# Gated attention output: PE transposes replaced by VectorE block transposes and a DRAM round trip on the Pool queue

A Trainium2 kernel in raw Bass, reviewed for correctness before it was run.

## The reference

~~~python
import math
import jax, jax.numpy as jnp
from jax import lax
import numpy as np
D_MODEL = 2048
BATCH = 1
SEQ = 256
DEPTH = 1
HEAD_DIM = 128
A_HEADS = 8
A_WIDTH = A_HEADS * HEAD_DIM
IDX_HEADS = 16
IDX_DIM = 64
TOPK_MAX = 256
B_HEADS = 4
B_WIDTH = B_HEADS * 2 * HEAD_DIM
Q_BLOCK = 128
ROPE_THETA = 10000.0
NORM_EPS = 1e-6
SUBLN_EPS = 1e-5
SPLIT_SIZES = (
    A_WIDTH, A_WIDTH, A_WIDTH, A_WIDTH,
    IDX_HEADS * IDX_DIM, IDX_DIM, IDX_HEADS,
    B_WIDTH, B_WIDTH, B_WIDTH, B_WIDTH,
    D_MODEL, D_MODEL,
)
IN_COLS = sum(SPLIT_SIZES)
kernel_name = 'hybrid_dsa_diffattn_gated_merge'
def rms_norm(x, gain, eps=NORM_EPS):
    xf = x.astype(jnp.float32)
    y = xf * lax.rsqrt(jnp.mean(xf * xf, axis=-1, keepdims=True) + eps)
    return (y * gain.astype(jnp.float32)).astype(x.dtype)
def rope_tables(positions, dim):
    inv_freq = ROPE_THETA ** (-jnp.arange(0, dim, 2, dtype=jnp.float32) / dim)
    ang = positions.astype(jnp.float32)[..., None] * inv_freq
    return jnp.cos(ang), jnp.sin(ang)
def apply_rope(x, cos, sin):
    shape = cos.shape[:2] + (1,) * (x.ndim - 3) + cos.shape[-1:]
    c = cos.reshape(shape).astype(x.dtype)
    s = sin.reshape(shape).astype(x.dtype)
    x1, x2 = jnp.split(x, 2, axis=-1)
    return jnp.concatenate([x1 * c - x2 * s, x2 * c + x1 * s], axis=-1)
def setup_inputs(seed: int = 0) -> dict:
    key = jax.random.key(seed)
    ks = jax.random.split(key, 16)
    f32 = jnp.float32
    x = jax.random.normal(ks[0], (BATCH, SEQ, D_MODEL), f32)
    positions = jnp.broadcast_to(jnp.arange(SEQ, dtype=jnp.int32), (BATCH, SEQ))
    norm_gain = 1.0 + 0.02 * jax.random.normal(ks[1], (DEPTH, D_MODEL), f32)
    w_in = jax.random.normal(ks[2], (DEPTH, D_MODEL, IN_COLS), f32) * D_MODEL ** -0.5
    a_q_gain = 1.0 + 0.02 * jax.random.normal(ks[3], (DEPTH, HEAD_DIM), f32)
    a_k_gain = 1.0 + 0.02 * jax.random.normal(ks[4], (DEPTH, HEAD_DIM), f32)
    b_q_gain = 1.0 + 0.02 * jax.random.normal(ks[5], (DEPTH, HEAD_DIM), f32)
    b_k_gain = 1.0 + 0.02 * jax.random.normal(ks[6], (DEPTH, HEAD_DIM), f32)
    lambda_q1 = 0.1 * jax.random.normal(ks[7], (DEPTH, HEAD_DIM), f32)
    lambda_k1 = 0.1 * jax.random.normal(ks[8], (DEPTH, HEAD_DIM), f32)
    lambda_q2 = 0.1 * jax.random.normal(ks[9], (DEPTH, HEAD_DIM), f32)
    lambda_k2 = 0.1 * jax.random.normal(ks[10], (DEPTH, HEAD_DIM), f32)
    b_subln_gain = 1.0 + 0.02 * jax.random.normal(ks[11], (DEPTH, 2 * HEAD_DIM), f32)
    w_o_a = jax.random.normal(ks[12], (DEPTH, A_WIDTH, D_MODEL), f32) * A_WIDTH ** -0.5
    w_o_b = jax.random.normal(ks[13], (DEPTH, B_WIDTH, D_MODEL), f32) * B_WIDTH ** -0.5
    w_out = jax.random.normal(ks[14], (DEPTH, D_MODEL, D_MODEL), f32) * D_MODEL ** -0.5
    return {'x': x, 'positions': positions, 'norm_gain': norm_gain, 'w_in': w_in,
            'a_q_gain': a_q_gain, 'a_k_gain': a_k_gain, 'b_q_gain': b_q_gain, 'b_k_gain': b_k_gain,
            'lambda_q1': lambda_q1, 'lambda_k1': lambda_k1, 'lambda_q2': lambda_q2, 'lambda_k2': lambda_k2,
            'b_subln_gain': b_subln_gain, 'w_o_a': w_o_a, 'w_o_b': w_o_b, 'w_out': w_out}
def reference(x, positions, norm_gain, w_in, a_q_gain, a_k_gain, b_q_gain, b_k_gain,
              lambda_q1, lambda_k1, lambda_q2, lambda_k2, b_subln_gain, w_o_a, w_o_b, w_out):
    B, S, _ = x.shape
    nb = S // Q_BLOCK
    topk = min(TOPK_MAX, S // 4)
    offsets = np.cumsum(SPLIT_SIZES)[:-1].tolist()
    cos_h, sin_h = rope_tables(positions, HEAD_DIM)
    cos_i, sin_i = rope_tables(positions, IDX_DIM)
    key_idx = jnp.arange(S)
    q_idx_blocks = jnp.arange(S).reshape(nb, Q_BLOCK)
    def to_blocks(t):
        return jnp.swapaxes(t.reshape((B, nb, Q_BLOCK) + t.shape[2:]), 0, 1)
    def from_blocks(t):
        return jnp.swapaxes(t, 0, 1).reshape((B, S) + t.shape[3:])
    for l in range(DEPTH):
        h = rms_norm(x, norm_gain[l])
        proj = jnp.einsum('bsd,dn->bsn', h, w_in[l])
        (qa, ka, va, ga, qi, ki, wi, qb, kb, vb, gb, ma, mb) = jnp.split(proj, offsets, axis=-1)
        qa = apply_rope(rms_norm(qa.reshape(B, S, A_HEADS, HEAD_DIM), a_q_gain[l]), cos_h, sin_h)
        ka = apply_rope(rms_norm(ka.reshape(B, S, A_HEADS, HEAD_DIM), a_k_gain[l]), cos_h, sin_h)
        va = va.reshape(B, S, A_HEADS, HEAD_DIM)
        qi = apply_rope(qi.reshape(B, S, IDX_HEADS, IDX_DIM), cos_i, sin_i)
        ki = apply_rope(ki, cos_i, sin_i)
        wi = wi * (IDX_HEADS ** -0.5 * IDX_DIM ** -0.5)
        def a_block(args):
            qa_b, qi_b, wi_b, t_b = args
            rel = jax.nn.relu(jnp.einsum('bqhd,bsd->bqhs', qi_b, ki).astype(jnp.float32))
            score = jnp.einsum('bqhs,bqh->bqs', rel, wi_b.astype(jnp.float32))
            causal = key_idx[None, :] <= t_b[:, None]
            score = jnp.where(causal[None], score, -jnp.inf)
            _, sel = lax.top_k(score, topk)
            k_sel = jax.vmap(lambda kk, ii: kk[ii])(ka, sel)
            v_sel = jax.vmap(lambda vv, ii: vv[ii])(va, sel)
            s = jnp.einsum('bqhd,bqkhd->bqhk', qa_b, k_sel).astype(jnp.float32) * HEAD_DIM ** -0.5
            valid = (sel <= t_b[None, :, None])[:, :, None, :]
            p = jax.nn.softmax(jnp.where(valid, s, -jnp.inf), axis=-1)
            return jnp.einsum('bqhk,bqkhd->bqhd', p.astype(v_sel.dtype), v_sel)
        oa = lax.map(a_block, (to_blocks(qa), to_blocks(qi), to_blocks(wi), q_idx_blocks))
        oa = from_blocks(oa).reshape(B, S, A_WIDTH)
        lambda_init = 0.8 - 0.6 * math.exp(-0.3 * l)
        lam = (jnp.exp(jnp.sum(lambda_q1[l].astype(jnp.float32) * lambda_k1[l].astype(jnp.float32)))
               - jnp.exp(jnp.sum(lambda_q2[l].astype(jnp.float32) * lambda_k2[l].astype(jnp.float32)))
               + lambda_init)
        qb = apply_rope(rms_norm(qb.reshape(B, S, B_HEADS, 2, HEAD_DIM), b_q_gain[l]), cos_h, sin_h)
        kb = apply_rope(rms_norm(kb.reshape(B, S, B_HEADS, 2, HEAD_DIM), b_k_gain[l]), cos_h, sin_h)
        vb = vb.reshape(B, S, B_HEADS, 2 * HEAD_DIM)
        def b_block(args):
            q_b, t_b = args
            s = jnp.einsum('bqhcd,bshcd->bhcqs', q_b, kb).astype(jnp.float32) * HEAD_DIM ** -0.5
            causal = key_idx[None, :] <= t_b[:, None]
            p = jax.nn.softmax(jnp.where(causal[None, None, None], s, -jnp.inf), axis=-1)
            attn = p[:, :, 0] - lam * p[:, :, 1]
            return jnp.einsum('bhqs,bshe->bqhe', attn.astype(vb.dtype), vb)
        ob = from_blocks(lax.map(b_block, (to_blocks(qb), q_idx_blocks)))
        ob = (rms_norm(ob, b_subln_gain[l], SUBLN_EPS) * (1.0 - lambda_init)).reshape(B, S, B_WIDTH)
        ya = jnp.einsum('bsc,cd->bsd', oa * jax.nn.silu(ga), w_o_a[l])
        yb = jnp.einsum('bsc,cd->bsd', ob * jax.nn.silu(gb), w_o_b[l])
        merged = jax.nn.sigmoid(ma) * ya + jax.nn.sigmoid(mb) * yb
        x = x + jnp.einsum('bsd,de->bse', merged, w_out[l])
    return x
_drawn_inputs = setup_inputs
def setup_inputs(seed=0):
    import zlib
    import numpy as np
    out = dict(_drawn_inputs(seed))
    spreads = {}
    factors = {'norm_gain': 4.18,
     'a_q_gain': 8.0,
     'a_k_gain': 8.0,
     'b_q_gain': 8.0,
     'b_k_gain': 8.0,
     'lambda_k1': 57.728,
     'lambda_q2': 7.039,
     'lambda_k2': 4.773,
     'b_subln_gain': 27.199,
     'lambda_q1': 8.0}
    for name, (base, spread) in spreads.items():
        noise = np.random.default_rng([zlib.crc32(name.encode()), seed]).standard_normal(out[name].shape)
        drawn = base * np.exp(spread * noise) if base else spread * noise
        out[name] = __import__('jax').numpy.asarray(drawn.astype(out[name].dtype))
    for name, factor in factors.items():
        out[name] = (out[name] * factor).astype(out[name].dtype)
    return out
~~~

## The kernel before

This version passed the check below.

Parts that the change does not touch are left out, as marked.

~~~python
from contextlib import ExitStack
import concourse.bass as bass
from concourse import mybir
from concourse.alu_op_type import AluOpType as ALU
ACT = mybir.ActivationFunctionType
F32 = mybir.dt.float32
F32R = mybir.dt.float32r
I32 = mybir.dt.int32
P = 128
D = 2048
S = 256
LAST_PIECES = ((0, slice(0, 512)), (1, slice(0, 256)), (1, slice(256, 512)))
RT = S // P
KT = D // P
HD = 128
IDX_HEADS, IDX_DIM = 16, 64
TOPK = S // 4
A_HEADS, B_HEADS = 8, 4
NORM_EPS, SUBLN_EPS = 1e-6, 1e-5
LAMBDA_INIT = 0.2
SCALE = HD ** -0.5
IDX_SCALE = IDX_HEADS ** -0.5 * IDX_DIM ** -0.5
CW = 512
BLOCK = 32
X_CUTS = (0, 1, 2, 4, 6, 8, 10, 12, 14, 16)
X_FRONT = KT + HD // 2
EARLY = 3
X_OWN_AFTER = ((1, 3), (1, 5), (1, 7), (2, 1))
CK = 8
RING = 4
WARM_UP = 9
KIWI = IDX_DIM + IDX_HEADS
IDX_W = (384, 384, 256 + KIWI)
IDX_BLOCKS = tuple(w // P for w in IDX_W)
A_W = A_HEADS * HD
COL = {}
# ... lines 37 to 40 left out
    _at += _width
IN_COLS = _at
C_QK, C_V, C_G, C_M = 3, 11, 15, 19
C_O = 27
U_O = C_O * CK
U_W = U_O + 8 * 4
U_END = U_W + 4 * CK
C_INDEX = C_V + 1
U_TOPK = (C_INDEX + 4) * CK
U_A = U_TOPK + CK
U_B = U_A + 4 * A_HEADS
U_OGT = U_B + 8 * B_HEADS
assert U_OGT + 16 == U_O
NEG = -1.0e30
MARK = -3.0e38
TWO_PI_1 = 6.28125
TWO_PI_2 = 0.0019350051879882812
TWO_PI_3 = 3.0199159819e-07
ROUND = 12582912.0
PI_BELOW = 3.1415925
HALF_PI = 1.5707963267948966
FIRST_UNITS = ((0, 0), (1, 0), (0, 1), (1, 1)) + tuple((c, i) for c in range(2) for i in range(2, CK))
FIRST_END = CK + 2
assert IDX_W[0] == IDX_W[1]
def chunk_end(c):
    return FIRST_END if isinstance(c, int) and c == 0 else c * CK + CK
def chunk_width(c):
    return IDX_W[c] if c < C_QK else CW
INDEX_CHUNKS = (C_INDEX, C_INDEX + 2)
def index_head(c, i):
    if not C_INDEX <= c < C_INDEX + 4:
        return None
    at = (c - C_INDEX) % 2 * CK + i
    h = at - 1 if at <= 4 else at // 2 + 1 if at % 2 == 0 else None
# ... lines 75 to 83 left out
def build_layer(nc, x, x_columns, positions, w_in, a_q_gain, a_k_gain, b_q_gain, b_k_gain,
# ... lines 85 to 87 left out
    with ExitStack() as ctx:
# ... lines 89 to 98 left out
        def sem(name):
            return ctx.enter_context(nc.semaphore(name))
# ... lines 101 to 111 left out
        QI, QA, KA, QB, KB = 0, 8, 16, 24, 32
# ... lines 113 to 123 left out
        K_LO, Q_LO, K_FIRST = slice(0, S), slice(S, S + P), slice(S + P, CW)
# ... lines 125 to 144 left out
        roped = sb("roped", [P, RT, CW])
        roped_r = sb("roped_r", [P, RT, CW], F32R, at=roped_at)
        swapped_at = place[0]
        swapped = sb("swapped", [P, RT, CW])
        swapped_r = sb("swapped_r", [P, RT, CW], F32R, at=swapped_at)
        turned_home = nc.dram_tensor("turned", (P, RT * CW), F32, kind="Internal").ap()
        turned_rows = turned_home.rearrange("(q j) (c n) -> c j q n", j=BLOCK, c=P // BLOCK)
        def blocks_of(t):
            return t[:, :, :].rearrange("p r (b c i) -> p c (r b) i", c=P // BLOCK, i=BLOCK)
        landing = v[:, 0, A_W:2 * A_W]
        def columns_of(r):
            return landing.rearrange("p (q r a b i) -> p r a b q i", q=P // BLOCK, r=RT, a=2, i=BLOCK)[:, r]
        def by_blocks(t):
            return t.rearrange("p a b (q i) -> p a b q i", i=BLOCK)
        QB_COLS = 3 * P
        work_flat = [stage[:, :, :].rearrange("p r n -> p (r n)"),
                     roped[:, :, :].rearrange("p r n -> p (r n)"),
                     swapped[:, :, :].rearrange("p r n -> p (r n)")]
        masked = [work_flat[0][:, i * QB_COLS:(i + 1) * QB_COLS] for i in range(2)]
        probs = [work_flat[1][:, i * QB_COLS:(i + 1) * QB_COLS] for i in range(2)]
        probs_r = [roped_r[:, :, :].rearrange("p r n -> p (r n)")[:, i * QB_COLS:(i + 1) * QB_COLS] for i in range(2)]
        probsT = [work_flat[2][:, i * QB_COLS:(i + 1) * QB_COLS] for i in range(2)]
        pT_hi = [swapped_r[:, :, :].rearrange("p r n -> p (r n)")[:, i * QB_COLS:(i + 1) * QB_COLS] for i in range(2)]
        rel = masked + probs
        score = sb("score", [P, QB_COLS])
# ... lines 170 to 173 left out
        ki_hi = sb("ki_hi", [P, S], F32R)
        ki_lo, ki_first = g_r[:, 1, S:2 * S], g[:, 1, 2 * S:2 * S + P]
        qi_lo = g_r[:, 1, 2 * S + P:2 * S + 9 * P].rearrange("p (b s) -> p b s", s=P)
        w_idx = sb("w_idx", [P, RT, IDX_HEADS])
# ... lines 178 to 206 left out
        ps = ctx.enter_context(nc.psum_tensor("ps", [P, 8, CW], F32))
# ... lines 208 to 222 left out
        chunk_out, tail_out = sem("chunk_out"), sem("tail_out")
        split_T, split_hi, split_lo = sem("split_T"), sem("split_hi"), sem("split_lo")
        reduced, sin_ready = sem("reduced"), sem("sin_ready")
        index_tables_ready, tables_ready = sem("index_tables_ready"), sem("tables_ready")
        lam_sums, lam_exps = sem("lam_sums"), sem("lam_exps")
        x_squares, rstd_ready = sem("x_squares"), sem("rstd_ready")
        h_squares, r_h_ready, rope_done = sem("h_squares"), sem("r_h_ready"), sem("rope_done")
        qk_turned, turned_kept, turned_back = sem("qk_turned"), sem("turned_kept"), sem("turned_back")
        qk_transposed, qkT_ready, qk_lo_ready = sem("qk_transposed"), sem("qkT_ready"), sem("qk_lo_ready")
        idx_scores, idx_relu, idx_added = sem("idx_scores"), sem("idx_relu"), sem("idx_added")
        scores, neg_max_ready, probs_ready = sem("scores"), sem("neg_max_ready"), sem("probs_ready")
        probsT_psum, probsT_ready, heads_psum, og_ready = (sem("probsT_psum"), sem("probsT_ready"),
                                                           sem("heads_psum"), sem("og_ready"))
        mixed = sem("mixed")
        vb_hi_ready, vb_lo_ready, pT_lo_ready = sem("vb_hi_ready"), sem("vb_lo_ready"), sem("pT_lo_ready")
        o_squares, r_o_ready = sem("o_squares"), sem("r_o_ready")
        gates_ready = sem("gates_ready")
        merged = sem("merged")
        last_pieces, rest_added = sem("last_pieces"), sem("rest_added")
        dve_wrote = sem("dve_wrote")
        block = ctx.enter_context(nc.Block())
        @block.sync
        def _(sp):
            def load_x(j):
                at = slice(X_FRONT + X_CUTS[j] * S, X_FRONT + X_CUTS[j + 1] * S)
                sp.dma_start(xt[:, at], x_columns[:, at]).then_inc(x_landed[j], 16)
            def load_x_own(part):
# ... lines 250 to 257 left out
            def load(slot, u, weights, k0, col, width=CW):
                if not isinstance(u, int) or u >= RING:
                    sp.wait_ge(lo_ready, u - (RING - 1))
                src = weights[0][k0 * P:(k0 + 2) * P, bass.ds(col, width)].rearrange("(k p) n -> p k n", p=P)
                sp.dma_start(raw[:, slot, :, 0:width], src).then_inc(raw_landed[slot], 16)
            def load_chunk(c, col, width=CW):
                for i in range(CK):
# ... lines 265 to 285 left out
            for c, col in ((2, COL["qi"] + IDX_W[0] + IDX_W[1]),):
                for i in range(CK):
# ... lines 288 to 290 left out
                    for to, row in rows[i:i + 1] if c == 2 and i < CK - 1 else rows[i:] if c == 2 else ():
                        sp.dma_start(to, row[0].partition_broadcast(P)).then_inc(consts_landed, 16)
            with sp.Fori(0, 2) as branch:
                with sp.Fori(0, 4) as n:
# ... lines 295 to 304 left out
            load_projections(0)
            sp.wait_ge(split_lo, 16)
            sp.dma_start(g[:, :, :], x_rows).then_inc(res_landed, 16)
            with sp.Fori(1, 4) as n:
# ... lines 309 to 324 left out
        def _(pool):
            nc.gpsimd.memset(ident[:, :], 0.0).then_inc(pool_wrote, 1)
            nc.gpsimd.memset(bias_b[:, :], 0.0).then_inc(pool_wrote, 1)
            nc.gpsimd.memset(half[:, :], -0.5).then_inc(pool_wrote, 1)
            pool.wait_ge(pool_wrote, 3)
            nc.gpsimd.affine_select(out=ident[:, :], in_=ident[:, :], compare_op=ALU.not_equal, fill=1.0,
                                    base=0, pattern=[[-1, P]], channel_multiplier=1).then_inc(ident_made, 1)
            pool.wait_ge(ident_made, 1)
            nc.gpsimd.tensor_copy(ident_r[:, :], ident[:, :]).then_inc(ident_ready, 1)
            for start in (0, 2 * P):
# ... lines 335 to 342 left out
            def settle():
                pool.wait_ge(pool_wrote, wrote[0])
            tt, ts = nc.gpsimd.tensor_tensor, nc.gpsimd.tensor_scalar
            def root(out, mean, total, n, width, eps):
                mark(ts(mean, total, 1.0 / n, eps, ALU.mult, ALU.add))
                settle()
                return tt(out, mean, half[:, 0:width], ALU.pow)
            pool.wait_ge(x_landed[0], 16)
            pool.wait_ge(phases_landed, 16)
            mark(nc.gpsimd.tensor_copy(pos_f[:, :], pos_i[:, :]))
            settle()
# ... lines 354 to 369 left out
            settle()
            tt(absr, turns, red1, ALU.subtract).then_inc(reduced, 1)
            pool.wait_ge(sin_ready, 2)
            mark(ts(nsin_t, sin_t, -1.0, None, ALU.mult))
            settle()
            rows = [[t[:, r * 64:(r + 1) * 64] for t in (cos_t, nsin_t, sin_t)] for r in range(RT)]
            for r, (c_r, *s_r) in enumerate(rows):
                for b in range(2):
                    half_b = slice(b * 32, b * 32 + 32)
                    nc.gpsimd.tensor_copy(tab_ci[:, r, half_b], c_r[:, 0:64:2]).then_inc(index_tables_ready, 1)
                    nc.gpsimd.tensor_copy(tab_si[:, r, half_b], s_r[b][:, 0:64:2]).then_inc(index_tables_ready, 1)
            pool.wait_ge(x_squares, 1)
            root(rstd, ms_x, ss_x, D, RT, NORM_EPS).then_inc(rstd_ready, 1)
            half_shape = [P, 4, HD // 2]
            pool.wait_ge(consts_landed, 9 * 16)
            for r, (c_r, *s_r) in enumerate(rows):
                for b in range(2):
# ... lines 387 to 392 left out
            for n in range(8):
                pool.wait_ge(h_squares, n + 1)
                root(r_h, ms_h, ss_h, HD, 8, NORM_EPS).then_inc(r_h_ready, 1)
                pool.wait_ge(qk_turned, n + 1)
                pool.dma_start(turned_home, swapped[:, :, :].rearrange("p r n -> p (r n)")).then_inc(turned_kept, 16)
                pool.wait_ge(turned_kept, 16 * n + 16)
                if n == 0:
                    pool.wait_ge(lam_sums, 1)
                    pool.wait_ge(qk_transposed, C_QK)
                else:
                    pool.wait_ge(qk_lo_ready, C_QK + n)
                for c in range(P // BLOCK):
                    to = landing[c * BLOCK:(c + 1) * BLOCK, :]
                    pool.dma_start(to.rearrange("j (q n) -> j q n", q=P // BLOCK), turned_rows[c]).then_inc(turned_back, 16)
            for h in range(B_HEADS):
                pool.wait_ge(o_squares, h + 1)
                root(r_o, ms_o, ss_o, 2 * HD, RT, SUBLN_EPS).then_inc(r_o_ready, 1)
        @block.tensor
        def _(pe):
            mm = nc.tensor.matmul
            def unit(u, slot, k0, s_hi, s_lo, bank, first, last, width=CW):
                w_hi, w_lo = (t[:, slot, :, 0:width] for t in (hi, lo))
                pe.wait_ge(lo_ready, u + 1)
                order = [(j, r) for j in range(2) for r in range(RT)]
                for j, r in order:
                    a_hi = s_hi[:, k0 + j, r * P:(r + 1) * P]
                    a_lo = s_lo[:, k0 + j, r * P:(r + 1) * P]
                    o = ps[:, bank + r, 0:width]
                    mm(o, a_hi, w_hi[:, j], start=first and j == 0, stop=False)
                    mm(o, a_hi, w_lo[:, j], start=False, stop=False)
                    ins = mm(o, a_lo, w_hi[:, j], start=False, stop=j == 1 and last)
                ins.then_inc(unit_done, 1)
            def early_unit(u):
                c, unit_k = FIRST_UNITS[u]
                def products(stationary, moving, j, first=False, last=False):
                    for r in range(RT):
                        ins = mm(ps[:, chunk_bank(c) + r, 0:IDX_W[0]], stationary[:, 2 * unit_k + j, r * P:(r + 1) * P],
                                 moving[:, u % RING, j, 0:IDX_W[0]], start=first, stop=last)
                    return ins
                for j in range(2):
                    pe.wait_ge(hi_first if j == 0 and u < EARLY else hi_ready, u + 1)
                    pe.wait_ge(x_hi_first if j == 0 and u == 0 else split_hi, unit_k + 1)
                    products(hT_hi, hi, j, first=unit_k == 0 and j == 0)
                    pe.wait_ge(x_lo_first if j == 0 and u == 0 else split_lo, unit_k + 1)
                    products(hT_lo, hi, j)
                for j in range(2):
# ... lines 439 to 446 left out
            def transpose_roped(n, blocks):
# ... lines 448 to 458 left out
                ins.then_inc(qk_transposed, 1)
            def transpose_step(rows, bank):
                for b in range(2):
                    for r in range(RT):
                        o = ps[:, bank, b * S + r * P:b * S + (r + 1) * P]
                        ins = nc.tensor.transpose(o.bitcast(F32R), rows(b, r), ident_r[:, :])
                ins.then_inc(split_T, 1)
            def warm_up(count):
                for _ in range(count):
# ... lines 468 to 509 left out
            def qk_scores(t, q_block, k_block, bank):
# ... lines 511 to 514 left out
                mm(o, of_map(t, Q_LO, m_r), qk_hi[:, k_block, :], start=False, stop=True).then_inc(scores, 1)
            def transpose_probs(src, head):
                for b in range(3):
                    ins = nc.tensor.transpose(ps[:, T0 + head % 2, b * P:(b + 1) * P].bitcast(F32R),
                                              src[:, b * P:(b + 1) * P], ident_r[:, :])
                ins.then_inc(probsT_psum, 1)
            def weighted_values(pT, bank, col, width):
# ... lines 522 to 524 left out
                mm(o[:, width:2 * width], pT[:, 2 * P:3 * P], v[:, 1, col:col + width],
                   start=False, stop=True).then_inc(heads_psum, 1)
            def split_values(hi_T, col):
                width, o = 2 * HD, ps[:, S0, :]
                for t, keys in enumerate(((0,), (0, 1))):
                    for n, r in enumerate(keys):
# ... lines 531 to 534 left out
                        ins = mm(to, pT_lo[:, at], vb_hi[:, r, cols], start=False, stop=r == keys[-1])
                ins.then_inc(heads_psum, 1)
            for c in range(C_V, C_O):
                for i in range(CK):
# ... lines 539 to 541 left out
                    if c - 1 in INDEX_CHUNKS and i == 0:
                        pe.wait_ge(idx_relu, 8 * INDEX_CHUNKS.index(c - 1) + 4)
                    if U_A <= u < U_B:
                        h, step = divmod(u - U_A, 4)
                        if step == 0:
# ... lines 547 to 550 left out
                            else:
                                pe.wait_ge(og_ready, h - 1)
                            qk_scores(h, QA + h, KA + h, S0 + h % 2)
                        if step == 2:
                            pe.wait_ge(probs_ready, h + 1)
                            transpose_probs(probs_r[h % 2], h)
                        if step == 3:
                            pe.wait_ge(probsT_ready, h + 1)
                            weighted_values(probsT[h % 2], S0 + h % 2, h * HD, HD)
                    if U_B <= u < U_OGT:
                        h, step = divmod(u - U_B, 8)
                        if step == 0:
                            pe.wait_ge(og_ready, A_HEADS + h)
                            for n in range(2):
                                qk_scores(A_HEADS + 2 * h + n, QB + 2 * h + n, KB + 2 * h + n, S0 + n)
                        if step == 4:
                            pe.wait_ge(mixed, h + 1)
                            transpose_probs(probs_r[0], h)
                        if step == 5:
                            if h == 0:
                                pe.wait_ge(vb_lo_ready, 2)
                            pe.wait_ge(pT_lo_ready, h + 1)
                            split_values(pT_hi[h % 2], 2 * h * HD)
                    if u >= U_OGT and i % 4 == 0:
                        pe.wait_ge(og_ready, A_HEADS + B_HEADS)
                        first = (u - U_OGT) // 2
                        if first >= 2:
                            pe.wait_ge(split_lo, 8 + first)
                        for n in (first, first + 1):
                            transpose_step(lambda b, r: g_r[:, r, (2 * n + b) * P:(2 * n + b + 1) * P], T0 + n % 2)
                    w_in_unit(c, i, chunk_bank(c))
            def merged_steps(n):
                pe.wait_ge(merged, n + 1)
                pe.wait_ge(split_lo, n * 2 + 16)
                for half in range(2):
                    transpose_step(lambda b, r: stage_r[:, r, (2 * half + b) * P:(2 * half + b + 1) * P], T0 + half)
            def projections(n):
                for branch in range(2):
                    for i in range(4):
                        first = isinstance(n, int)
                        if not first and branch == 0 and i == 2:
                            merged_steps(n - 1)
                        if i == 0 and first:
                            pe.wait_ge(chunk_out, C_O - 1 + branch)
                            pe.wait_ge(split_lo, 8 + 4 * (branch + 1))
                        if i == 0 and not first:
                            pe.wait_ge(tail_out, n * 2 + (branch - 1))
                        unit(n * 8 + (U_O + 4 * branch + i), i, 8 * branch + 2 * i, ogT_hi, ogT_lo, 2 * branch,
                             i == 0, i == 3)
            def row_products(i, r, stop):
# ... lines 601 to 630 left out
            for n in range(4):
                for i in range(CK):
# ... lines 633 to 635 left out
                        pe.wait_ge(tail_out, 6 + n + 1)
                    if n == 0 and i in (0, 6, 7):
                        pe.wait_ge(split_lo, {0: 22, 6: 23, 7: 24}[i])
                    if n < 3 or i < CK - RING:
                        unit(U_W + CK * n + i, i % RING, 2 * i, hT_hi, hT_lo, 2 * (n % 2), i == 0, i == CK - 1)
            last_units()
        @block.scalar
        def _(act):
            activation = nc.scalar.activation
            at = slice(0, X_FRONT + X_CUTS[1] * S)
            act.dma_start(xt[:, at], x_columns[:, at]).then_inc(x_landed[0], 16)
            def split_hi_step(t, dst, k0, bank):
                act.wait_ge(split_T, t - 7)
                activation(dst[:, bass.ds(k0, 2), :], ps[:, bank, :].rearrange("p (k s) -> p k s", k=2),
                           ACT.Copy).then_inc(split_hi, 1)
            def x_hi(t):
                for j in range(len(X_CUTS) - 1):
                    if X_CUTS[j] == 2 * t:
                        act.wait_ge(x_landed[j], 16)
                for k in (2 * t, 2 * t + 1):
                    ins = activation(hT_hi[:, k, :], x_tile(k), ACT.Copy, scale=gainT[:, k:k + 1])
                ins.then_inc(split_hi, 1)
            def early_hi(u, j):
                act.wait_ge((raw_first[u], raw_landed[u])[j], 16)
                activation(hi[:, u, j, 0:IDX_W[0]], raw[:, u, j, 0:IDX_W[0]],
                           ACT.Copy).then_inc((hi_first, hi_ready)[j], 1)
            def make_hi(u, slot, turn, width=CW):
                act.wait_ge(raw_landed[slot], turn * 16 + 16)
                if not isinstance(u, int) or u >= RING:
                    act.wait_ge(unit_done, u - (RING - 1))
                activation(hi[:, slot, :, 0:width], raw[:, slot, :, 0:width], ACT.Copy).then_inc(hi_ready, 1)
            def make_hi_ahead(c, i):
                width = chunk_width(c + (i + RING) // CK) if isinstance(c, int) else CW
                make_hi(c * CK + (i + RING), i % RING, c * 2 + (i // RING + 1), width)
            def chunk_to(c, dst, func=ACT.Copy, bank=None, width=CW):
                bank = chunk_bank(c) if bank is None else bank
                act.wait_ge(unit_done, chunk_end(c))
                for r in range(RT):
                    own = isinstance(c, int) and c < C_QK
# ... lines 675 to 698 left out
            def qkT_out(n):
                act.wait_ge(turned_back, 64 * (n - C_QK) + 64)
                if (n - C_QK) // 2 % 2 == 0:
                    activation(by_blocks(of_blocks(n, slice(P, S), qk_hi)), columns_of(1), ACT.Copy)
                    activation(by_blocks(of_blocks(n, slice(0, P), qkT)), columns_of(0),
                               ACT.Copy).then_inc(qkT_ready, 1)
                else:
                    for r in range(RT):
                        activation(by_blocks(of_blocks(n, slice(r * P, (r + 1) * P), qk_hi)), columns_of(r), ACT.Copy)
                    activation(by_blocks(of_four(n, K_FIRST, m)), columns_of(0), ACT.Copy).then_inc(qkT_ready, 1)
            def index_T_out(n):
                act.wait_ge(qk_transposed, n + 1)
# ... lines 711 to 720 left out
            act.wait_ge(x_landed[1], 16)
            activation(hT_hi[:, 1, :], x_tile(1), ACT.Copy, scale=gainT[:, 1:2]).then_inc(split_hi, 1)
            early_hi(0, 1)
            for u in range(1, FIRST_END):
# ... lines 725 to 774 left out
            def probsT_out(head, buf):
                act.wait_ge(probsT_psum, head + 1)
                activation(probsT[buf] if head < A_HEADS else pT_hi[buf], ps[:, T0 + buf, 0:QB_COLS], ACT.Copy).then_inc(probsT_ready, 1)
            for c in range(C_V, C_O):
                for i in range(CK):
# ... lines 780 to 805 left out
                    if c == U_TOPK // CK and i in (2, 4):
                        at = slice((i - 2) // 2 * CW, i // 2 * CW)
                        act.wait_ge(chunk_out, C_G)
                        activation(vb_hi[:, :, at], v[:, :, A_W:2 * A_W][:, :, at], ACT.Copy).then_inc(vb_hi_ready, 1)
                    if U_A <= u < U_B:
                        h, step = divmod(u - U_A, 4)
                        if step == 0:
                            exps(h, h % 2, h % 2)
                        if step == 2:
                            probsT_out(h, h % 2)
                    if U_B <= u < U_OGT:
                        h, step = divmod(u - U_B, 8)
                        if u == U_B:
                            act.wait_ge(lam_sums, 1)
                            activation(lam_e, lam_s, ACT.Exp).then_inc(lam_exps, 1)
                        if step == 0:
                            for n in range(2):
                                exps(A_HEADS + 2 * h + n, n, n)
                        if step == 3:
                            probsT_out(A_HEADS + h, h % 2)
                        if step == 5:
                            act.wait_ge(heads_psum, A_HEADS + h + 1)
                            for t in range(RT):
                                ins = activation(masked[t][:, 0:2 * HD], ps[:, S0, t * 2 * HD:(t + 1) * 2 * HD],
                                                 ACT.Square, scale=inv_p[:, t:t + 1], accum_out=ss_o[:, t:t + 1])
                            ins.then_inc(o_squares, 1)
                    if u >= U_OGT and i % 2 == 0:
                        n = (u - U_OGT) // 2
                        split_hi_step(8 + n, ogT_hi, 2 * n, T0 + n % 2)
                        if n >= 1 and n <= 6:
                            act.wait_ge(chunk_out, C_M + n)
                            part = m[:, :, (n - 1) * CW:n * CW]
                            activation(part, part, ACT.Sigmoid).then_inc(gates_ready, 1)
                    make_hi_ahead(c, i)
            def merged_hi(n, half):
                t = n * 2 + half
                split_hi_step(t + 16, hT_hi, t * 2, T0 + half)
            def tail_hi_ahead(n, i):
                make_hi(n * 8 + (U_O + i + RING), i % RING, n * 2 + (U_O // RING + i // RING + 1))
            chunk_to(C_O - 1, lambda r: m[:, r, 7 * CW:8 * CW], ACT.Sigmoid)
            for i in range(8):
                tail_hi_ahead(0, i)
# ... lines 848 to 861 left out
        def _(dve):
# ... lines 863 to 867 left out
            def settle():
                dve.wait_ge(dve_wrote, wrote[0])
            def split_lo_step(t, dst, src_hi, k0, bank):
                dve.wait_ge(split_hi, t + 1)
                tt(dst[:, bass.ds(k0, 2), :], ps[:, bank, :].rearrange("p (k s) -> p k s", k=2),
                   src_hi[:, bass.ds(k0, 2), :].bitcast(F32), ALU.subtract).then_inc(split_lo, 1)
            def x_lo_tile(k):
                return stt(hT_lo[:, k, :], x_tile(k), gainT[:, k:k + 1], hT_hi[:, k, :].bitcast(F32),
                           ALU.mult, ALU.subtract)
            def x_lo(t):
                dve.wait_ge(split_hi, t + 1)
                x_lo_tile(2 * t)
                x_lo_tile(2 * t + 1).then_inc(split_lo, 1)
            def make_lo(u, slot, width=CW):
                dve.wait_ge(hi_ready, u + 1)
                tt(lo[:, slot, :, 0:width], raw[:, slot, :, 0:width], hi[:, slot, :, 0:width].bitcast(F32),
                   ALU.subtract).then_inc(lo_ready, 1)
            def make_lo_ahead(c, i):
                width = chunk_width(c + (i + RING) // CK) if isinstance(c, int) else CW
                make_lo(c * CK + (i + RING), i % RING, width)
            def rope_products(n, width, cos_of, sin_of, rows, cols=CW):
                heads, hw = cols // width, width // 2
                src, cos_out, sin_out = (t[:, :, 0:cols].rearrange("p r (h d) -> p r h d", d=width)
# ... lines 891 to 902 left out
            def rope_sum(cols=CW):
                settle()
                tt(roped[:, :, 0:cols], roped[:, :, 0:cols], swapped[:, :, 0:cols], ALU.add).then_inc(rope_done, 1)
            def norm_rope(n, i_tab, step):
                if step == 0:
# ... lines 908 to 948 left out
            def turn(n):
                dve.wait_ge(rope_done, n + 1)
                nc.vector.transpose(swapped[:, :, :].rearrange("p r n -> p (r n)"), blocks_of(roped)).then_inc(qk_turned, 1)
            def qk_lo_out(n):
                dve.wait_ge(qkT_ready, n + 1)
# ... lines 954 to 960 left out
            x_lo_tile(0).then_inc(x_lo_first, 1)
            dve.wait_ge(split_hi, 1)
            x_lo_tile(1).then_inc(split_lo, 1)
            for j in range(2):
                dve.wait_ge((hi_first, hi_ready)[j], 1)
                tt(lo[:, 0, j, 0:IDX_W[0]], raw[:, 0, j, 0:IDX_W[0]], hi[:, 0, j, 0:IDX_W[0]].bitcast(F32),
                   ALU.subtract).then_inc((lo_first, lo_ready)[j], 1)
            for u in range(1, FIRST_END):
                if FIRST_UNITS[u][0] == 0:
# ... lines 970 to 973 left out
            for c in range(1, C_QK + 2):
                for i in range(CK):
                    if c == 4 and i == 4:
# ... lines 977 to 979 left out
                        settle()
                        nc.vector.reduce_sum(lam_s, lam_prod, axis=mybir.AxisListType.X).then_inc(lam_sums, 1)
                    start = {1: 4, 2: 2}.get(c, 1)
                    if c <= C_QK and i in (start, start + 1):
# ... lines 984 to 1000 left out
                        qk_lo_out(c - 2)
                    make_lo_ahead(c, i)
            def masked_max(buf, bank, bias, n, tile):
                dve.wait_ge(scores, tile + 1)
                for t, at in enumerate((slice(0, P), slice(P, QB_COLS))):
                    j = 2 * n + t
                    mark(nc.vector.tensor_tensor_reduce(
                        out=masked[buf][:, at], in0=ps[:, bank, at], in1=bias[:, at], scale=1.0, scalar=MARK,
                        op0=ALU.add, op1=ALU.max, accum_out=max_s[:, j:j + 1]))
                settle()
                ts(neg_max[:, 2 * n:2 * n + 2], max_s[:, 2 * n:2 * n + 2], -SCALE, None,
                   ALU.mult).then_inc(neg_max_ready, 1)
            def topk_round():
                tiles = (slice(0, P), slice(P, QB_COLS))
                settle()
                for t, at in enumerate(tiles):
                    mark(nc.vector.max(top8[:, t], score[:, at]))
                settle()
                for t, at in enumerate(tiles):
                    mark(nc.vector.match_replace(score[:, at], top8[:, t], score[:, at], MARK))
            for c in range(C_V, C_O):
                for i in range(CK):
                    u = c * CK + i
                    if c == C_V and 1 <= i <= 3:
                        norm_rope(c - 1, 3, i - 1)
# ... lines 1026 to 1050 left out
                    if U_A <= u < U_B:
# ... lines 1052 to 1055 left out
                        if step == 1 and h < 2:
                            at = slice(h * CW, (h + 1) * CW)
                            dve.wait_ge(vb_hi_ready, h + 1)
                            tt(vb_lo[:, :, at], v[:, :, A_W:2 * A_W][:, :, at], vb_hi[:, :, at].bitcast(F32),
                               ALU.subtract).then_inc(vb_lo_ready, 1)
                        if step == 3:
                            dve.wait_ge(probs_ready, h + 1)
                            mark(nc.vector.reciprocal(inv_p[:, 2 * n:2 * n + 2], sum_p[:, 2 * n:2 * n + 2]))
                            dve.wait_ge(heads_psum, h + 1)
                            dve.wait_ge(chunk_out, C_G + 2)
                            settle()
                            for t in range(RT):
                                part = g[:, t, h * HD:(h + 1) * HD]
                                ins = stt(part, ps[:, S0 + n, t * HD:(t + 1) * HD], inv_p[:, 2 * n + t:2 * n + t + 1],
                                          part, ALU.mult, ALU.mult)
                            ins.then_inc(og_ready, 1)
                    if c == C_M and i in (1, 2):
                        r = i - 1
# ... lines 1074 to 1077 left out
                    if U_B <= u < U_OGT:
# ... lines 1079 to 1082 left out
                        if step == 2:
                            dve.wait_ge(probs_ready, A_HEADS + 2 * h + 2)
                            mark(nc.vector.reciprocal(inv_p, sum_p))
                            if h == 0:
# ... lines 1087 to 1096 left out
                        if step == 3:
                            dve.wait_ge(probsT_ready, A_HEADS + h + 1)
                            tt(pT_lo[:, :], ps[:, T0 + h % 2, 0:QB_COLS], pT_hi[h % 2].bitcast(F32),
                               ALU.subtract).then_inc(pT_lo_ready, 1)
                        if step == 6:
                            dve.wait_ge(r_o_ready, h + 1)
                            mark(tt(f_o, r_o, inv_p[:, 0:2], ALU.mult))
                            settle()
                            for t in range(RT):
                                at = A_W + h * 2 * HD
                                part = g[:, t, at:at + 2 * HD]
                                ins = stt(part, ps[:, S0, t * 2 * HD:(t + 1) * 2 * HD], f_o[:, t:t + 1], part,
                                          ALU.mult, ALU.mult)
                            ins.then_inc(og_ready, 1)
                    if u >= U_OGT and i % 2 == 0:
                        n = (u - U_OGT) // 2
                        split_lo_step(8 + n, ogT_lo, ogT_hi, 2 * n, T0 + n % 2)
                    make_lo_ahead(c, i)
            def add_residual(u, n):
                dve.wait_ge(unit_done, u)
                if n == 0:
                    dve.wait_ge(res_landed, 16)
                part = g[:, :, n * CW:(n + 1) * CW]
                bank = 2 * (n % 2)
                tt(part, ps[:, bank:bank + 2, :], part, ALU.add).then_inc(tail_out, 1)
            def gate_a(n):
                dve.wait_ge(unit_done, n * 8 + (U_O + 4))
                part = m[:, :, bass.ds(n * CW, CW)]
                tt(part, ps[:, 0:2, :], part, ALU.mult).then_inc(tail_out, 1)
            def gate_b_and_merge(n):
                dve.wait_ge(unit_done, n * 8 + (U_O + 8))
                a_part, b_part = (m[:, :, bass.ds(n * CW + b * D, CW)] for b in range(2))
                tt(b_part, ps[:, 2:4, :], b_part, ALU.mult).then_inc(tail_out, 1)
                dve.wait_ge(tail_out, n * 2 + 2)
                dve.wait_ge(split_T, n * 2 + 8)
                tt(stage[:, :, :], a_part, b_part, ALU.add).then_inc(merged, 1)
            def merged_lo(n, half):
                t = n * 2 + half
                split_lo_step(t + 16, hT_lo, hT_hi, t * 2, T0 + half)
            def tail_lo_ahead(n, i):
                make_lo(n * 8 + (U_O + i + RING), i % RING)
            for i in range(8):
                if i == 4:
                    dve.wait_ge(gates_ready, 6)
                    dve.wait_ge(chunk_out, C_O)
                    gate_a(0)
                tail_lo_ahead(0, i)
# ... lines 1144 to 1172 left out
_INS = ["x", "x_columns", "positions", "w_in", "a_q_gain", "a_k_gain", "b_q_gain", "b_k_gain",
        "lambda_q1", "lambda_k1", "lambda_q2", "lambda_k2", "b_subln_gain", "w_o_a", "w_o_b", "w_out"]
def kernel(**inputs):
# ... lines 1176 to 1188 left out
    for name in _INS:
        a = _np.ascontiguousarray(laid_out[name] if name in laid_out else inputs[name])
        arrays[f"in_{name}"] = a
        args.append(nc.dram_tensor(f"in_{name}", a.shape, _mybir.dt.from_np(a.dtype), kind="ExternalInput").ap())
    args.append(nc.dram_tensor("out_0", (1, S, D), _mybir.dt.from_np(_np.dtype("float32")),
# ... lines 1194 to 1197 left out
~~~

## The change

The change takes the transposes of the gated attention output off TensorE. VectorE turns 32x32 blocks of `g` in four groups of 512 columns, each after its heads are finished. The Pool queue then writes each group to a DRAM scratch and brings it back with its blocks rearranged, into dead blocks of `qkT`. ScalarE and VectorE split the landed columns into `ogT_hi` and `ogT_lo`, so most of the movement hides behind the B heads and PE keeps only projection matmuls in that stretch.

~~~diff
--- before.py
+++ after.py
@@ -49,8 +49,9 @@
 U_TOPK = (C_INDEX + 4) * CK
 U_A = U_TOPK + CK
 U_B = U_A + 4 * A_HEADS
 U_OGT = U_B + 8 * B_HEADS
+TURNS = (1, 4, 2 * 8 + 1, 3 * 8 + 7)
 assert U_OGT + 16 == U_O
 NEG = -1.0e30
 MARK = -3.0e38
 TWO_PI_1 = 6.28125
@@ -153,8 +154,17 @@
             return t[:, :, :].rearrange("p r (b c i) -> p c (r b) i", c=P // BLOCK, i=BLOCK)
         landing = v[:, 0, A_W:2 * A_W]
         def columns_of(r):
             return landing.rearrange("p (q r a b i) -> p r a b q i", q=P // BLOCK, r=RT, a=2, i=BLOCK)[:, r]
+        gated_home = nc.dram_tensor("gated", (4, P, RT * CW), F32, kind="Internal").ap()
+        def four_blocks(first):
+            return qkT[:, first:first + 4, :].rearrange("p b s -> p (b s)")
+        gated_turned = [four_blocks(16), four_blocks(20), four_blocks(24), swapped[:, :, :].rearrange("p r n -> p (r n)")]
+        gated_landing = [four_blocks(8), four_blocks(12), four_blocks(32), four_blocks(36)]
+        def gated_columns(a, r):
+            return gated_landing[a].rearrange("p (q r b i) -> p r b q i", q=P // BLOCK, r=RT, i=BLOCK)[:, r]
+        def k_tiles(t, a, r):
+            return t[:, 4 * a:4 * a + 4, r * P:(r + 1) * P].rearrange("p b (q i) -> p b q i", i=BLOCK)
         def by_blocks(t):
             return t.rearrange("p a b (q i) -> p a b q i", i=BLOCK)
         QB_COLS = 3 * P
         work_flat = [stage[:, :, :].rearrange("p r n -> p (r n)"),
@@ -233,8 +243,9 @@
         scores, neg_max_ready, probs_ready = sem("scores"), sem("neg_max_ready"), sem("probs_ready")
         probsT_psum, probsT_ready, heads_psum, og_ready = (sem("probsT_psum"), sem("probsT_ready"),
                                                            sem("heads_psum"), sem("og_ready"))
         mixed = sem("mixed")
+        gated_turns, gated_kept, gated_back = sem("gated_turns"), sem("gated_kept"), sem("gated_back")
         vb_hi_ready, vb_lo_ready, pT_lo_ready = sem("vb_hi_ready"), sem("vb_lo_ready"), sem("pT_lo_ready")
         o_squares, r_o_ready = sem("o_squares"), sem("r_o_ready")
         gates_ready = sem("gates_ready")
         merged = sem("merged")
@@ -403,11 +414,32 @@
                     pool.wait_ge(qk_lo_ready, C_QK + n)
                 for c in range(P // BLOCK):
                     to = landing[c * BLOCK:(c + 1) * BLOCK, :]
                     pool.dma_start(to.rearrange("j (q n) -> j q n", q=P // BLOCK), turned_rows[c]).then_inc(turned_back, 16)
+            def keep_gated(a):
+                pool.wait_ge(gated_turns, a + 1)
+                pool.dma_start(gated_home[a], gated_turned[a]).then_inc(gated_kept, 16)
+            def bring_gated(a):
+                pool.wait_ge(gated_kept, 16 * a + 16)
+                rows = gated_home[a].rearrange("(q j) (c n) -> c j q n", j=BLOCK, c=P // BLOCK)
+                for c in range(P // BLOCK):
+                    to = gated_landing[a][c * BLOCK:(c + 1) * BLOCK, :]
+                    pool.dma_start(to.rearrange("j (q n) -> j q n", q=P // BLOCK), rows[c]).then_inc(gated_back, 16)
             for h in range(B_HEADS):
+                if h == 0:
+                    keep_gated(0)
+                    keep_gated(1)
+                if h == 2:
+                    keep_gated(2)
                 pool.wait_ge(o_squares, h + 1)
                 root(r_o, ms_o, ss_o, 2 * HD, RT, SUBLN_EPS).then_inc(r_o_ready, 1)
+                if h == 0:
+                    bring_gated(0)
+                    bring_gated(1)
+                if h == 2:
+                    bring_gated(2)
+            keep_gated(3)
+            bring_gated(3)
         @block.tensor
         def _(pe):
             mm = nc.tensor.matmul
             def unit(u, slot, k0, s_hi, s_lo, bank, first, last, width=CW):
@@ -570,15 +602,8 @@
                             if h == 0:
                                 pe.wait_ge(vb_lo_ready, 2)
                             pe.wait_ge(pT_lo_ready, h + 1)
                             split_values(pT_hi[h % 2], 2 * h * HD)
-                    if u >= U_OGT and i % 4 == 0:
-                        pe.wait_ge(og_ready, A_HEADS + B_HEADS)
-                        first = (u - U_OGT) // 2
-                        if first >= 2:
-                            pe.wait_ge(split_lo, 8 + first)
-                        for n in (first, first + 1):
-                            transpose_step(lambda b, r: g_r[:, r, (2 * n + b) * P:(2 * n + b + 1) * P], T0 + n % 2)
                     w_in_unit(c, i, chunk_bank(c))
             def merged_steps(n):
                 pe.wait_ge(merged, n + 1)
                 pe.wait_ge(split_lo, n * 2 + 16)
@@ -644,9 +669,9 @@
             activation = nc.scalar.activation
             at = slice(0, X_FRONT + X_CUTS[1] * S)
             act.dma_start(xt[:, at], x_columns[:, at]).then_inc(x_landed[0], 16)
             def split_hi_step(t, dst, k0, bank):
-                act.wait_ge(split_T, t - 7)
+                act.wait_ge(split_T, t - 15)
                 activation(dst[:, bass.ds(k0, 2), :], ps[:, bank, :].rearrange("p (k s) -> p k s", k=2),
                            ACT.Copy).then_inc(split_hi, 1)
             def x_hi(t):
                 for j in range(len(X_CUTS) - 1):
@@ -658,8 +683,15 @@
             def early_hi(u, j):
                 act.wait_ge((raw_first[u], raw_landed[u])[j], 16)
                 activation(hi[:, u, j, 0:IDX_W[0]], raw[:, u, j, 0:IDX_W[0]],
                            ACT.Copy).then_inc((hi_first, hi_ready)[j], 1)
+            def gated_hi(a, r):
+                if a == 0 and r == 0:
+                    act.wait_ge(heads_psum, A_HEADS + B_HEADS)
+                if a >= 2 and r == 0:
+                    act.wait_ge(split_lo, 8 + 2 * (a - 1))
+                act.wait_ge(gated_back, 64 * a + 64)
+                activation(k_tiles(ogT_hi, a, r), gated_columns(a, r), ACT.Copy).then_inc(split_hi, 1)
             def make_hi(u, slot, turn, width=CW):
                 act.wait_ge(raw_landed[slot], turn * 16 + 16)
                 if not isinstance(u, int) or u >= RING:
                     act.wait_ge(unit_done, u - (RING - 1))
@@ -830,9 +862,9 @@
                                                  ACT.Square, scale=inv_p[:, t:t + 1], accum_out=ss_o[:, t:t + 1])
                             ins.then_inc(o_squares, 1)
                     if u >= U_OGT and i % 2 == 0:
                         n = (u - U_OGT) // 2
-                        split_hi_step(8 + n, ogT_hi, 2 * n, T0 + n % 2)
+                        gated_hi(n // 2, n % 2)
                         if n >= 1 and n <= 6:
                             act.wait_ge(chunk_out, C_M + n)
                             part = m[:, :, (n - 1) * CW:n * CW]
                             activation(part, part, ACT.Sigmoid).then_inc(gates_ready, 1)
@@ -1009,8 +1041,19 @@
                         op0=ALU.add, op1=ALU.max, accum_out=max_s[:, j:j + 1]))
                 settle()
                 ts(neg_max[:, 2 * n:2 * n + 2], max_s[:, 2 * n:2 * n + 2], -SCALE, None,
                    ALU.mult).then_inc(neg_max_ready, 1)
+            def turn_gated(a):
+                dve.wait_ge(og_ready, (8, 8, 10, 12)[a])
+                for r in range(RT):
+                    src = g[:, r, a * CW:(a + 1) * CW].rearrange("p (b c i) -> p c b i", c=P // BLOCK, i=BLOCK)
+                    to = gated_turned[a].rearrange("p (c r n) -> p r c n", c=P // BLOCK, r=RT)[:, r]
+                    ins = nc.vector.transpose(to.rearrange("p c (b i) -> p c b i", i=BLOCK), src)
+                ins.then_inc(gated_turns, 1)
+            def gated_lo(a, r):
+                dve.wait_ge(split_hi, 9 + 2 * a + r)
+                tt(k_tiles(ogT_lo, a, r), gated_columns(a, r), k_tiles(ogT_hi, a, r).bitcast(F32),
+                   ALU.subtract).then_inc(split_lo, 1)
             def topk_round():
                 tiles = (slice(0, P), slice(P, QB_COLS))
                 settle()
                 for t, at in enumerate(tiles):
@@ -1107,11 +1150,13 @@
                                 part = g[:, t, at:at + 2 * HD]
                                 ins = stt(part, ps[:, S0, t * 2 * HD:(t + 1) * 2 * HD], f_o[:, t:t + 1], part,
                                           ALU.mult, ALU.mult)
                             ins.then_inc(og_ready, 1)
+                    if u - U_B in TURNS:
+                        turn_gated(TURNS.index(u - U_B))
                     if u >= U_OGT and i % 2 == 0:
                         n = (u - U_OGT) // 2
-                        split_lo_step(8 + n, ogT_lo, ogT_hi, 2 * n, T0 + n % 2)
+                        gated_lo(n // 2, n % 2)
                     make_lo_ahead(c, i)
             def add_residual(u, n):
                 dve.wait_ge(unit_done, u)
                 if n == 0:
@@ -1127,9 +1172,8 @@
                 dve.wait_ge(unit_done, n * 8 + (U_O + 8))
                 a_part, b_part = (m[:, :, bass.ds(n * CW + b * D, CW)] for b in range(2))
                 tt(b_part, ps[:, 2:4, :], b_part, ALU.mult).then_inc(tail_out, 1)
                 dve.wait_ge(tail_out, n * 2 + 2)
-                dve.wait_ge(split_T, n * 2 + 8)
                 tt(stage[:, :, :], a_part, b_part, ALU.add).then_inc(merged, 1)
             def merged_lo(n, half):
                 t = n * 2 + half
                 split_lo_step(t + 16, hT_lo, hT_hi, t * 2, T0 + half)
~~~

## The check

The check is the build for the chip, then a run in the instruction-level simulator with its race detector on. The run must end, and the outputs must be finite and agree with the reference within bounds. The ways it can end:

A. it passes
B. a data race: two accesses to the same memory (SBUF, PSUM or DRAM) that nothing orders, a PSUM bank conflict among them
C. a semaphore race: a wait that different increments can meet, or an increment or clear that is not ordered with a wait and can change what the wait sees
D. deadlock or hang: instructions wait on each other for ever, whether the build finds the cycle, the simulator stops, or the run times out
E. NaN or inf turns up in an output or on the way
F. wrong values: finite, but they differ from the reference by more than the check allows
G. a read of memory that was never written or still holds another tile's data, or an access out of bounds
H. the build refuses the kernel: no space, an operand or instruction that the hardware rules do not allow, or a check of the builder such as low-precision accumulation
I. the chip stops the program with an error

## The review, before the run

**Layout.** `turn_gated` gives turned[32q+j, (c,r,b,i)] = g[32q+i, r, 512a+128b+32c+j]. The four DMAs put that at landing[32c+j, (q,r,b,i)]. `gated_columns` and `k_tiles` then give ogT[p, 4a+b, 128r+32q+i], which is feature 128(4a+b)+p of the right token. This is correct. Each operand has at most three free dims, in line with the existing `turn` and `by_blocks` code.

**When sources are ready.** `TURNS` is 1, 4, 17, 31 past `U_B`, with og_ready thresholds 8, 8, 10, 12. VectorE raises og_ready at U_A+31 for the last A head, and at U_B+14 and U_B+30 for B heads 1 and 3. All of these come earlier in its own stream.

**Reused `qkT` blocks.**
- Blocks 16–23 (KA) and 8–15 (QA) die with the A scores.
- Blocks 24–27 and 32–35 serve B heads 0 and 1 only.
- Blocks 36–39 die with B head 3.
- VectorE waited on `scores` for each of these before it turns. Pool inherits that through `gated_turns`.
- `swapped` is free for group 3: heads_psum → o_squares → r_o_ready precedes og_ready 12.
- The `qkT` and `ogT` declarations are not shown. The waits `heads_psum` 12 and `split_lo` 10 and 12 in `gated_hi` fit `ogT_hi` lying over blocks 0–15, and they close that reuse.

**Counts.**
- split_hi and split_lo start at 8 and gain 8, so `9 + 2 * a + r`, PE's 12 and 16, and SP's 16 all hold.
- split_T loses 8, and `t - 15` gives 1 for t=16.
- The wait dropped from `gate_b_and_merge` is covered. `unit_done` for the eighth unit of trip n follows `merged_steps(n - 1)` on in-order PE.

**Deadlock.** Pool needs turns 1 and 2 (U_B+1, U_B+4) before `o_squares` 1. VectorE first needs `r_o_ready` at U_B+6. Turn 3 falls at U_B+17, before r_o of head 2 at U_B+22. There is no cycle.

**DMA semaphores: the place that deserves the least trust.** Pool runs `keep_gated(0)` then `keep_gated(1)` with no wait on completion between them. Both DMAs carry `.then_inc(gated_kept, 16)`. `bring_gated(0)` then executes `pool.wait_ge(gated_kept, 16 * a + 16)`, which is 16, while up to 32 may arrive from two transfers in flight. DMA 1's increments, or a mix of both, can satisfy the wait meant for DMA 0. Pool would then read `gated_home[0]` with its write not proven finished. The Trainium skill's DMA page states this rule: queue order is not completion order, and each in-flight transfer needs its own semaphore.

`gated_back` has the same shape and is wider. `bring_gated(0)` issues four DMAs, and `bring_gated(1)` issues four more without waiting for 64. ScalarE waits `gated_back, 64 * a + 64`, which for group 0 is 64 out of a possible 128. Any mix of the eight transfers worth 64 can meet it. `bring_gated(2)` adds four more without waiting for 128, and group 3 follows without waiting for 192. The last wait, 256, is unambiguous. No other edge orders group 0's transfers before ScalarE's first read of them: `heads_psum` says nothing about them.

The older code avoids this. It uses `x_landed[j]` and `raw_landed[slot]` separately. It waits on `turned_kept` after every single DMA, and it issues the next `turned_back` group only after `qk_lo_ready` proves the last one was consumed. In simulated time the early groups have probably landed long before U_OGT, so values would likely be right. A detector that works on ordering should still object, first at the 16 on `gated_kept`. It would accept the code only if it treats transfers on one Pool queue as completing in order. It might instead report the result as a data race on `gated_home[0]` or the landing blocks.

**Numerics.** The hi/lo split is the same and only its source moves from PSUM to SBUF. The block transpose moves fp32 values unchanged.

Chances: A 0.20, B 0.10, C 0.61, D 0.02, E 0.01, F 0.02, G 0.01, H 0.02, I 0.01.

Forecast: C

## The result

The version failed with a semaphore race.

~~~text
SemaphoreRace: Pool (I-957) waits for semaphore $167 gated_kept >= 16, which can be met by Pool (I-949) (incremented it to 16) and also by Pool (I-951) (incremented it to 32): on hardware the wait may pass after either.
~~~

## The repair

A later version passed the same check. Against the failing version:

~~~diff
--- before.py
+++ after.py
@@ -238,19 +238,20 @@
         x_squares, rstd_ready = sem("x_squares"), sem("rstd_ready")
         h_squares, r_h_ready, rope_done = sem("h_squares"), sem("r_h_ready"), sem("rope_done")
         qk_turned, turned_kept, turned_back = sem("qk_turned"), sem("turned_kept"), sem("turned_back")
         qk_transposed, qkT_ready, qk_lo_ready = sem("qk_transposed"), sem("qkT_ready"), sem("qk_lo_ready")
         idx_scores, idx_relu, idx_added = sem("idx_scores"), sem("idx_relu"), sem("idx_added")
         scores, neg_max_ready, probs_ready = sem("scores"), sem("neg_max_ready"), sem("probs_ready")
         probsT_psum, probsT_ready, heads_psum, og_ready = (sem("probsT_psum"), sem("probsT_ready"),
                                                            sem("heads_psum"), sem("og_ready"))
         mixed = sem("mixed")
-        gated_turns, gated_kept, gated_back = sem("gated_turns"), sem("gated_kept"), sem("gated_back")
+        gated_turns = sem("gated_turns")
+        gated_kept, gated_back = ([sem(f"gated_{what}_{a}") for a in range(4)] for what in ("kept", "back"))
         vb_hi_ready, vb_lo_ready, pT_lo_ready = sem("vb_hi_ready"), sem("vb_lo_ready"), sem("pT_lo_ready")
         o_squares, r_o_ready = sem("o_squares"), sem("r_o_ready")
         gates_ready = sem("gates_ready")
         merged = sem("merged")
         last_pieces, rest_added = sem("last_pieces"), sem("rest_added")
         dve_wrote = sem("dve_wrote")
         block = ctx.enter_context(nc.Block())
         @block.sync
         def _(sp):
@@ -411,25 +412,25 @@
                     pool.wait_ge(lam_sums, 1)
                     pool.wait_ge(qk_transposed, C_QK)
                 else:
                     pool.wait_ge(qk_lo_ready, C_QK + n)
                 for c in range(P // BLOCK):
                     to = landing[c * BLOCK:(c + 1) * BLOCK, :]
                     pool.dma_start(to.rearrange("j (q n) -> j q n", q=P // BLOCK), turned_rows[c]).then_inc(turned_back, 16)
             def keep_gated(a):
                 pool.wait_ge(gated_turns, a + 1)
-                pool.dma_start(gated_home[a], gated_turned[a]).then_inc(gated_kept, 16)
+                pool.dma_start(gated_home[a], gated_turned[a]).then_inc(gated_kept[a], 16)
             def bring_gated(a):
-                pool.wait_ge(gated_kept, 16 * a + 16)
+                pool.wait_ge(gated_kept[a], 16)
                 rows = gated_home[a].rearrange("(q j) (c n) -> c j q n", j=BLOCK, c=P // BLOCK)
                 for c in range(P // BLOCK):
                     to = gated_landing[a][c * BLOCK:(c + 1) * BLOCK, :]
-                    pool.dma_start(to.rearrange("j (q n) -> j q n", q=P // BLOCK), rows[c]).then_inc(gated_back, 16)
+                    pool.dma_start(to.rearrange("j (q n) -> j q n", q=P // BLOCK), rows[c]).then_inc(gated_back[a], 16)
             for h in range(B_HEADS):
                 if h == 0:
                     keep_gated(0)
                     keep_gated(1)
                 if h == 2:
                     keep_gated(2)
                 pool.wait_ge(o_squares, h + 1)
                 root(r_o, ms_o, ss_o, 2 * HD, RT, SUBLN_EPS).then_inc(r_o_ready, 1)
                 if h == 0:
@@ -683,19 +684,19 @@
             def early_hi(u, j):
                 act.wait_ge((raw_first[u], raw_landed[u])[j], 16)
                 activation(hi[:, u, j, 0:IDX_W[0]], raw[:, u, j, 0:IDX_W[0]],
                            ACT.Copy).then_inc((hi_first, hi_ready)[j], 1)
             def gated_hi(a, r):
                 if a == 0 and r == 0:
                     act.wait_ge(heads_psum, A_HEADS + B_HEADS)
                 if a >= 2 and r == 0:
                     act.wait_ge(split_lo, 8 + 2 * (a - 1))
-                act.wait_ge(gated_back, 64 * a + 64)
+                act.wait_ge(gated_back[a], 64)
                 activation(k_tiles(ogT_hi, a, r), gated_columns(a, r), ACT.Copy).then_inc(split_hi, 1)
             def make_hi(u, slot, turn, width=CW):
                 act.wait_ge(raw_landed[slot], turn * 16 + 16)
                 if not isinstance(u, int) or u >= RING:
                     act.wait_ge(unit_done, u - (RING - 1))
                 activation(hi[:, slot, :, 0:width], raw[:, slot, :, 0:width], ACT.Copy).then_inc(hi_ready, 1)
             def make_hi_ahead(c, i):
                 width = chunk_width(c + (i + RING) // CK) if isinstance(c, int) else CW
                 make_hi(c * CK + (i + RING), i % RING, c * 2 + (i // RING + 1), width)
~~~

## Why

The fault is one counter shared by two Pool transfers that are in flight together. `keep_gated(a)` issues `pool.dma_start(gated_home[a], gated_turned[a]).then_inc(gated_kept, 16)`. Before head 0, Pool runs `keep_gated(0)` and then `keep_gated(1)`. The second waits for `gated_turns` to reach 2, which says that VectorE has turned the second group. It does not say that the first transfer has landed. Pool then does the head 0 root and enters `bring_gated(0)`, whose first line is `pool.wait_ge(gated_kept, 16 * a + 16)`, a wait for 16.

By then both transfers may be outstanding, and together they add 32. The wait needs 16 of those increments and cannot tell whose they are. The message says the same: the wait for 16 can be met by the increment to 16 and by the one to 32. Only `keep_gated` increments this semaphore, and Pool issues its calls in the order 0, 1, 2, 3. So I-949 is the transfer of group 0 and I-951 that of group 1. The only wait for 16 on this semaphore is in `bring_gated(0)`, so that is I-957.

The other three waits on `gated_kept` are not ambiguous:

- `bring_gated(1)` waits for 32, the whole sum issued by then.
- `keep_gated(2)` comes after that wait, so the 48 of `bring_gated(2)` is again the whole sum.
- The 64 of group 3 is likewise the whole sum.

`gated_back` had the same weakness on a larger scale. Each `bring_gated` issues four transfers worth 64. No wait on `gated_back` holds a group until the one before has landed, and ScalarE waited with `act.wait_ge(gated_back, 64 * a + 64)` while later groups could be in flight. By that count alone, the waits for 64, 128 and 192 could each be met with increments of a later group. The tool stopped at `gated_kept`, so no run shows it reporting `gated_back`.

The repair makes four semaphores of each kind, `gated_kept, gated_back = ([sem(f"gated_{what}_{a}") for a in range(4)] for what in ("kept", "back"))`. `gated_kept[a]` now receives one transfer, and the wait for 16 is its full total. `gated_back[a]` receives four, and the wait for 64 is their full total. Each wait therefore needs every increment its semaphore will ever get, whatever order the transfers finish in. That is a cure, because it orders the read of `gated_home[a]` and of the landing blocks after all of their own data.

The lines on `gated_kept` remove the reported race, and the lines on `gated_back` remove the unreported one. Giving `gated_turns` its own line is only a consequence of the split. It can stay one semaphore, since in-order VectorE increments it and a count of 2 implies 1.

Layout, block reuse and `split_hi`/`split_lo` counts are unchanged, and the repaired version passed with them. The evidence does not settle whether the old values would have been wrong in simulated time, nor whether repairing only `gated_kept` would have passed (not run).

## On a chip

Yes, it could: the Trainium skill's DMA page says that a transfer's 16 increments come from engines that finish independently, and it records stale data on trn2 when two transfers in flight shared a semaphore. Here Pool could copy back part of `gated_home[0]`, or ScalarE read a landing block, before all of the data had arrived, giving silent wrong values. How often the timing would allow it is not shown; the head 0 root between the issue and the first wait may often hide it.

## The review in hindsight

The forecast was right, in letter and in place. The deciding step was to list what is outstanding at the wait: "`bring_gated(0)` then executes `pool.wait_ge(gated_kept, 16 * a + 16)`, which is 16, while up to 32 may arrive from two transfers in flight." The tool's message gives the same two totals, 16 and 32, on the same wait.

Comparing with the older code helped, since `turned_kept` is waited on after each single transfer and `raw_landed[slot]` is one semaphore per slot. The review also extended the argument to `gated_back`, which the repair changed in the same way.

One small gap remains. The review did not say that the later `gated_kept` waits, 32, 48 and 64, each equal everything issued by then, so that on this semaphore only the first wait was at fault. It left open that the detector might take transfers on one Pool queue as completing in order; the message shows that it does not.

## What to carry to other kernels

When a change issues a second DMA before waiting for the first, add up every increment, landed or not, that can have been issued on the semaphore by the time each wait passes. A threshold below that sum does not say which transfer landed, even when both come from one queue, if the later one was issued before the earlier was known to have landed. Give each transfer or group in flight its own semaphore and wait for its whole total, or wait for the full count before issuing the next. Apply the same count to every semaphore along the path, because the checker's message here named only one of the two that the repair split.
